# A change to a kernel

A Trainium2 kernel in raw Bass. Each change is traced through the code before it is run; then its result is given, and at the end why.

## The inputs

From the reference program:

~~~python
D_MODEL = 1024
BATCH = 1
SEQ = 512
DEPTH = 2
GRID_W = 64
CTX_LEN = 256
ROPE_BASE = 10000.0
ALPHA = (2 * DEPTH) ** 0.25
BETA = (8 * DEPTH) ** -0.25
N_EVEN = (DEPTH + 1) // 2
N_ODD = DEPTH // 2
Q_BLOCK = 128
EPS = 1e-5
NEG = -1e30
H_MLA = 8
MLA_NOPE = 64
MLA_ROPE = 32
MLA_V = 64
MLA_Q_LORA = 384
MLA_KV_LORA = 256
H_RET = 4
RET_DK = 128
RET_DV = 128
RET_CHUNK = 128
AB_IN = MLA_Q_LORA + MLA_KV_LORA + MLA_ROPE + 2 * H_RET * RET_DK + 2 * H_RET * RET_DV
AB_MIX = H_MLA * MLA_V + H_RET * RET_DV
H_M = 8
M_DK = 64
M_DV = 128
M_CHUNK = 64
CONV_W = 3
M_IN = 2 * H_M * M_DK + 2 * H_M * M_DV + 4 * H_M
M_MIX = H_M * M_DV
D_FF = -(-8 * D_MODEL // (3 * 256)) * 256
kernel_name = 'hybrid_mla_retention_mlstm_dit'
_drawn_inputs = setup_inputs
def setup_inputs(seed: int = 0) -> dict:
    key = jax.random.key(seed)
    ks = jax.random.split(key, 24)
    f32 = jnp.float32
    D = D_MODEL
    def nrm(k, shape, s):
        return s * jax.random.normal(k, shape, f32)
    ret_base = jnp.log1p(-(2.0 ** (-5.0 - jnp.arange(H_RET, dtype=f32))))
    f_lin = jnp.linspace(3.0, 6.0, H_M, dtype=f32)
    zeros_h = jnp.zeros((H_M,), f32)
    gate_base = jnp.stack([zeros_h, f_lin, zeros_h, f_lin])
    return {
        'x': nrm(ks[0], (BATCH, SEQ, D), 1.0),
        'c': nrm(ks[1], (BATCH, D), 1.0),
        'ctx': nrm(ks[2], (BATCH, CTX_LEN, D), 1.0),
        'c_ctx': nrm(ks[3], (D,), 1.0),
        'mod_w': nrm(ks[4], (DEPTH, D, 6 * D), 0.5 * D ** -0.5),
        'mod_b': nrm(ks[5], (DEPTH, 6 * D), 0.02),
        'ln_g': 1.0 + nrm(ks[6], (DEPTH, 2, D), 0.02),
        'ln_b': nrm(ks[7], (DEPTH, 2, D), 0.02),
        'ffn_w_in': nrm(ks[8], (DEPTH, D, 2 * D_FF), D ** -0.5),
        'ffn_w_out': nrm(ks[9], (DEPTH, D_FF, D), BETA * D_FF ** -0.5),
        'ab_w_in': nrm(ks[10], (N_EVEN, D, AB_IN), D ** -0.5),
        'mla_q_norm': 1.0 + nrm(ks[11], (N_EVEN, MLA_Q_LORA), 0.02),
        'mla_w_uq': nrm(ks[12], (N_EVEN, MLA_Q_LORA, H_MLA * (MLA_NOPE + MLA_ROPE)), MLA_Q_LORA ** -0.5),
        'mla_kv_norm': 1.0 + nrm(ks[13], (N_EVEN, MLA_KV_LORA), 0.02),
        'mla_w_ukv': nrm(ks[14], (N_EVEN, MLA_KV_LORA, H_MLA * (MLA_NOPE + MLA_V)), MLA_KV_LORA ** -0.5),
        'ret_log_decay': ret_base * (1.0 + nrm(ks[15], (N_EVEN, 2, H_RET), 0.05)),
        'ab_w_out': nrm(ks[16], (N_EVEN, AB_MIX, D), BETA * AB_MIX ** -0.5),
        'm_w_in': nrm(ks[17], (N_ODD, D, M_IN), D ** -0.5),
        'm_conv_w': nrm(ks[18], (N_ODD, CONV_W, 2 * H_M * M_DK), CONV_W ** -0.5),
        'm_conv_b': nrm(ks[19], (N_ODD, 2 * H_M * M_DK), 0.02),
        'm_gate_b': gate_base[None] + nrm(ks[20], (N_ODD, 4, H_M), 0.1),
        'm_norm_g': 1.0 + nrm(ks[21], (N_ODD, M_MIX), 0.02),
        'm_w_out': nrm(ks[22], (N_ODD, M_MIX, D), BETA * M_MIX ** -0.5),
    }
def setup_inputs(seed=0):
    import zlib
    import numpy as np
    out = dict(_drawn_inputs(seed))
    spreads = {}
    factors = {'ctx': 3.534,
     'c_ctx': 2.898,
     'mod_b': 4.931,
     'mla_q_norm': 8.0,
     'mla_w_uq': 8.0,
     'mla_kv_norm': 8.0,
     'mla_w_ukv': 3.29,
     'ret_log_decay': 3.245,
     'm_conv_b': 8.0,
     'm_norm_g': 8.0}
    for name, (base, spread) in spreads.items():
        noise = np.random.default_rng([zlib.crc32(name.encode()), seed]).standard_normal(out[name].shape)
        drawn = base * np.exp(spread * noise) if base else spread * noise
        out[name] = __import__('jax').numpy.asarray(drawn.astype(out[name].dtype))
    for name, factor in factors.items():
        out[name] = (out[name] * factor).astype(out[name].dtype)
    return out
~~~

## The kernel

This version passes the check below. Parts that the changes do not touch are left out, as marked.

~~~python
from contextlib import ExitStack
import numpy as np
import concourse.bass as bass
from concourse import mybir
F32 = mybir.dt.float32
F32R = mybir.dt.float32r
ALU = mybir.AluOpType
ACT = mybir.ActivationFunctionType
AX = mybir.AxisListType
P = 128
D = 1024
KD = D // P
# ... lines 13 to 15 left out
LT = LAT // P
# ... lines 17 to 26 left out
H_M, M_DK, M_DV = 8, 64, 128
# ... lines 28 to 31 left out
UNIT = 1024
# ... lines 33 to 42 left out
V_QN, V_KVN, V_CW, V_CB, V_NG = 80, 83, 85, 109, 117
# ... lines 44 to 78 left out
    for first in range(0, P, ROPE):
# ... lines 80 to 87 left out
def build(nc, x, c, ctx, c_ctx, mod_w, mod_b, ln_g, ln_b, ffn_w_in, ffn_w_out, ab_w_in, mla_q_norm, mla_w_uq,
# ... lines 89 to 98 left out
    def sem(name):
        return es.enter_context(nc.semaphore(name))
# ... lines 101 to 113 left out
    epsc = sb("epsc", [P, 1])
# ... lines 115 to 166 left out
    _, wsp_out0 = under(("wsp_out0_pad", [P, 320], F32), ("wsp_out0", [P, 2, 2, UNIT], F32R))
# ... lines 168 to 181 left out
    oT_a, hb = under(("oT_a", [P, KD // 2, LAT], F32R), ("hb", [P, LT, D], F32))
# ... lines 183 to 189 left out
    mv = sb("mv", [P, TT, H_M, M_DV + 1], at=m1)
    hlo1 = under(("hlo1", [P, KD, T], F32R))
    hlo1_raw = under(("hlo1_raw", [P, KD, T], F32))
    mo_b = sb("mo_b", [P, LT, H_M // 2 * M_DV], at=m1)
    pe_b = sb("pe_b", [P, 2, 2, LAT], at=m1)
    qs_b = sb("qs_b", [P, 2, LAT], at=m1)
    hbt = sb("hbt", [P, 2, 2, 2, M_DV], at=m1)
# ... lines 197 to 215 left out
    _, wsp_out1 = under(("wsp_out1_pad", [P, 816], F32), ("wsp_out1", [P, 2, 2, UNIT], F32R))
    mst = sb("mst", [P, LT * H_M, 6], at=ph)
    mmv = sb("mmv", [P, LT * H_M, 2], at=ph)
    mrs = sb("mrs", [P, LT * H_M], at=ph)
    dab = sb("dab", [P, 2, 2, 2], at=ph)
    st_b = sb("states_b", [P, 2, LT, M_DV + 1], at=ph)
    sb("wlo_rest", [P, 2 * UNIT + 1 - (LT * H_M * 9 + 8 + 2 * LT * (M_DV + 1))], at=ph)
# ... lines 223 to 225 left out
    st_a = sb("states_a", [P, 2, LT, M_DV + 1], at=ph)
    oT_b = under(("oT_b", [P, 2, LAT], F32R))
    mo_a = sb("mo_a", [P, LT, H_M // 2 * M_DV], at=ph)
    dcol = sb("dcol", [P, 2, 2, LT], at=ph)
    pe_, qs, stt_, mo = (pe_a, pe_b), (qs_a, qs_b), (st_a, st_b), (mo_a, mo_b)
# ... lines 231 to 265 left out
    STAGES = (("mod00", KD), ("mod01", KD), ("in0", N_IN0), ("mod03", KD), ("mod04", KD), ("mod02", KD), ("mod10", KD),
              ("mod11", KD), ("mod05", KD), ("mod14", KD), ("mod15", KD), ("out0", N_OUT), ("ffn0", N_FFN), ("mod12", KD), ("mod13", KD), ("in1", N_IN1),
              ("out1", N_OUT), ("ffn1", N_FFN))
    NB = {}
# ... lines 270 to 291 left out
    NT = (T, LAT)
# ... lines 293 to 303 left out
    landed = [sem(f"landed{i}") for i in range(RING)]
    consts_in, tabs_in, x_in, wq_in, wkv_in, gate_in = (sem(s) for s in ("consts_in", "tabs_in", "x_in", "wq_in", "wkv_in", "gate_in"))
    unit_done = sem("unit_done")
    vec_T, vec_ev, scol_ok, xT_mm, xT_ev = (sem(s) for s in ("vec_T", "vec_ev", "scol_ok", "xT_mm", "xT_ev"))
    mod_row, mod_T = sem("mod_row"), sem("mod_T")
    mod_ev = sem("mod_ev")
    input_full, input_hi, input_lo, xa_done, gains_ok = (sem(s) for s in ("input_full", "input_hi", "input_lo", "xa_done", "gains_ok"))
    ln_sub, ln_subp = sem("ln_sub"), sem("ln_subp")
    ip_ev, sq_made, rms_mm, rms_ln, rms_ready, cq_norm = (sem(s) for s in ("ip_ev", "sq_made", "rms_mm", "rms_ln", "rms_ready", "cq_norm"))
    rope_mm, rope_ev, rope_done, rg_ready = (sem(s) for s in ("rope_mm", "rope_ev", "rope_done", "rg_ready"))
    strip_in, strip_exp = sem("strip_in"), sem("strip_exp")
    ret_s, ret_p, ret_o, ret_ev, ret_var, ret_rstd = (sem(s) for s in ("ret_s", "ret_p", "ret_o", "ret_ev", "ret_var", "ret_rstd"))
    mp_mm, mp_ev, mrope_mm, mrope_ev, mrope_done, qr_cp = (sem(s) for s in ("mp_mm", "mp_ev", "mrope_mm", "mrope_ev", "mrope_done", "qr_cp"))
    att_s, att_nmx, att_exp, att_t, att_tA, att_tB, att_o, att_n = (sem(s) for s in ("att_s", "att_nmx", "att_exp", "att_t", "att_tA", "att_tB", "att_o", "att_n"))
    oT_mm, oT_hi, oT_ev, z_ev = sem("oT_mm"), sem("oT_hi"), sem("oT_ev"), sem("z_ev")
    ln_sq, ln_sum1, ln_sum2, ln_mm, ln_mean, ln_var, ln_rstd, ln_norm, x_new = (sem(s) for s in ("ln_sq", "ln_sum1", "ln_sum2", "ln_mm", "ln_mean", "ln_var", "ln_rstd", "ln_norm", "x_new"))
    z_hi, z_lo, z_cols, late_gate = (sem(s) for s in ("z_hi", "z_lo", "z_cols", "late_gate"))
    hi_made, lo_made, ffn_tile, silu_done, h_done, uhi_done, ulo_done = (sem(s) for s in ("hi_made", "lo_made", "ffn_tile", "silu_done", "h_done", "uhi_done", "ulo_done"))
    kr_hi, qk_hi, qk_lo, att_r, att_p = (sem(s) for s in ("kr_hi", "qk_hi", "qk_lo", "att_r", "att_p"))
    gate_hi, gate_lo, gate_zero = (sem(s) for s in ("gate_hi", "gate_lo", "gate_zero"))
    gate_mm, gate_ev, f_ev, conv_done, silu_ev, vg_ev, pad_ok = (sem(s) for s in ("gate_mm", "gate_ev", "f_ev", "conv_done", "silu_ev", "vg_ev", "pad_ok"))
# ... lines 325 to 330 stand in the diff
    b_in, zg_made, mg_made, zc_dve, zc_pool, fin_rstd = (sem(s) for s in ("b_in", "zg_made", "mg_made", "zc_dve", "zc_pool", "fin_rstd"))
    fin_scaled, fin_pool, fin_dve = sem("fin_scaled"), sem("fin_pool"), sem("fin_dve")
    dve_step, act_step, pool_step = sem("dve_step"), sem("act_step"), sem("pool_step")
    F_COLS = [0, P, 2 * P, 3 * P, 4 * P, C_KR] + [C_RQ + P * i for i in range(4)] + [C_RK + P * i for i in range(4)]
    NF = len(F_COLS)
    RET_TILES = [(j, 0) for j in range(TT)] + [(j, 1) for j in range(LT, TT)]
    ATT_LAG = 3
    def paT_at(j, seg):
        return (j * LAT, LAT) if seg == 0 else (TT * LAT + (j - LT) * CTX, CTX)
    def ret_off(j, seg):
        return j * LAT if seg == 0 else TT * LAT + (j - LT) * CTX
    NP = H_M // 2
# ... lines 343 to 350 left out
    M_SCALE, R_SCALE, A_SCALE = M_DK ** -0.5, RET_D ** -0.5, DQ ** -0.5
# ... lines 352 to 374 left out
    NORM_ENDS = (2, 4, 6, 8)
# ... lines 376 to 378 left out
    def _(sp):
# ... lines 380 to 393 left out
        for f, c0 in enumerate(F_COLS):
# ... lines 395 to 426 left out
        for m in range(KD):
            n = NB["out0"] + m
            slot_free(n)
            unit(n, view(n % RING, KD), w_out[:, :, m * P:(m + 1) * P])
        def ffn_units(l):
            first = NB[f"ffn{l}"]
# ... lines 433 to 435 left out
            for third, (j0, nj) in enumerate(THIRDS):
                start = 0
                if third == 0:
                    for s in range(4):
                        slot_free(first + s)
                        c0 = (j0 + s // 2) * P + (s % 2) * D_FF
                        n = (first + s) % RING
                        unit(n, view(n, KD), w_up[:, :, c0:c0 + P])
                    start = 1
                with sp.Fori(start, nj // 2) as it:
                    for s in range(4):
                        sp.wait_ge(lo_made, it * 4 + (U + s - RING + 1))
                        n = (first + s) % RING
                        unit(n, view(n, KD), w_up[:, :, bass.ds(it * (2 * P) + ((j0 + s // 2) * P + (s % 2) * D_FF), P)])
                U += 2 * nj
                with sp.Fori(0, 2) as it:
                    for s in range(4):
                        sp.wait_ge(lo_made, it * 4 + (U + s - RING + 1))
                        n = (first + s) % RING
# ... lines 455 to 471 left out
        for m in range(KD):
            n = NB["out1"] + m
# ... lines 474 to 477 left out
        for by, t, q in FIN_OUT:
            made[by] += 1
            sp.wait_ge(fin_dve if by == "d" else fin_pool, made[by])
            cols = slice(512 * q, 512 * (q + 1))
            sp.dma_start(out[0, t * P:(t + 1) * P, cols], orow[:, t, cols]).then_inc(out_st, 16)
        sp.wait_ge(out_st, 16 * len(FIN_OUT))
    @block.tensor
    def _(pe):
# ... lines 486 to 492 left out
        def mod_rows(l, g, pair, first=0, end=KD):
# ... lines 494 to 500 left out
        def mod_rows_stacked(l, g, bank, first=0, end=KD):
# ... lines 502 to 557 left out
        def feature_chunk(f, ks):
            hi = DQ if f == 5 else P
            split_unit("in0", f)
            for k in ks:
                if f < 2:
                    pe.wait_ge(input_lo, k + 1)
                w_hi, w_lo = (wsp_in0[:, a, f % 2, k * P:k * P + hi] for a in range(2))
# ... lines 565 to 594 left out
        def token_major(stage, i0, banks, wsp, h_hi, h_lo, ready, between=()):
            for q in range(4):
                i = i0 + q
                split_unit(stage, i)
                for k in (2 * q, 2 * q + 1):
                    w_hi, w_lo = (wsp[a][:, i % 2, 512 * (k % 2):512 * (k % 2) + 512] for a in range(2))
                    for t, b in banks:
                        if k == 0:
                            ready(b)
                        cols = slice(t * P, (t + 1) * P)
                        mm = three(half(b), ((h_hi[:, k, cols], w_hi), (h_lo[:, k, cols], w_lo)), k == 0, k == KD - 1)
# ... lines 606 to 619 left out
        def ret_scores(h):
            pe.wait_ge(rope_done, 6 + h)
            for i, (j, seg) in enumerate(RET_TILES):
# ... lines 623 to 664 left out
        for m, (kind, i) in enumerate(MLA):
# ... lines 666 to 700 left out
        def att_scores(it):
# ... lines 702 to 709 left out
            tq = slice(t * P, (t + 1) * P)
# ... lines 711 to 755 left out
                if k == ATT_MOD_STEP - 1:
                    mod_columns(*ATT_MODS[q], half(7))
        def turn_chunk(l, c, source):
            for t in range(NT[l] // P):
                mm = pe.transpose(oT_bank(l, c)[:, t * P:(t + 1) * P], source(c, t), ident)
            mm.then_inc(oT_mm, 1)
        def m_source(c, t):
            return mo[c // 4][:, t, c % 4 * P:(c % 4 + 1) * P]
        def out_projection(l, source, h_lo, wsp):
# ... lines 765 to 772 stand in the diff
            for m in range(KD):
                if m < 4:
                    pe.wait_ge(oT_ev, KD * l + (5 + m if l == 0 else 2 * m + 1))
                else:
                    pe.wait_ge(z_ev, ZB[l] + m - 3)
                split_unit(f"out{l}", m)
                for k in range(KD):
                    if m == 0:
                        pe.wait_ge(oT_ev, KD * l + k + 1)
                    w_hi, w_lo = (wsp[:, a, m % 2, k * P:(k + 1) * P] for a in range(2))
                    mm = project(op_pair(m), w_hi, w_lo, out_hi(l, k), h_lo[:, k, :], k == 0, k == KD - 1, SEGS[l])
                mm.then_inc(unit_done, 1)
        def ln_sums(i):
            l = i // 2
            for q, (src, ready, count) in enumerate(((s1, ln_sum1, i + 1), (s2, ln_sum2, KD * (i + 1)))):
# ... lines 788 to 791 left out
        def ffn(l):
            U, J = FB[l], JB[l]
            z0 = ZB[l] + KD
            for third, (j0, nj) in enumerate(THIRDS):
                def tile(s, k, hi, lo, last):
                    return project(PS[s], w_part(s, 0)[:, k * P:(k + 1) * P], w_part(s, 1)[:, k * P:(k + 1) * P], hi, lo, k == 0, last, SEGS[l])
                def late_tile(s, k):
                    ws = slice(k * P, (k + 1) * P)
# ... lines 800 to 860 left out
        out_projection(0, lambda c, t: rg[:, t, (c - 4) * P:(c - 3) * P],
                       hx[:, 1], wsp_out0)
# ... lines 863 to 868 left out
        def m_chunk(f, k):
            w_hi, w_lo = (w[:, f % 2, k * P:(k + 1) * P] for w in (whi1, wlo1))
            return project(PS[f % 3], w_hi, w_lo, hT1[:, k, :], hlo1[:, k, :], k == 0, k == KD - 1,
# ... lines 872 to 956 left out
        def m_scores(p):
            pe.wait_ge(mexp, 4 * p + 4)
            for c in range(LT):
                for b in range(2):
                    rows, cols = slice(M_DK * b, M_DK * (b + 1)), slice(c * P, (c + 1) * P)
# ... lines 962 to 976 left out
        def m_values(i):
# ... lines 978 to 984 left out
            cols = slice(c * P, (c + 1) * P)
# ... lines 986 to 998 left out
            mm.then_inc(m_o, 1)
# ... lines 1000 to 1002 left out
        for p in range(1, NP + 1):
# ... lines 1004 to 1018 left out
            if p == NP:
                for c in range(4):
                    if c % 2 == 0:
                        pe.wait_ge(mn_done, c // 2 + 1)
# ... lines 1023 to 1048 left out
    def _(act):
        steps = 0
        def step(ins):
            nonlocal steps
            steps += 1
            ins.then_inc(act_step, 1)
            act.wait_ge(act_step, steps)
# ... lines 1056 to 1068 left out
        def split_high(stage, i, w_hi, width=UNIT):
            n = NB[stage] + i
            act.wait_ge(landed[n % RING], 16 * (n // RING + 1))
            if i >= 2:
                act.wait_ge(unit_done, UB[stage] + i - 1)
            act.activation(w_hi[:, i % 2, :], ring[:, n % RING, :], ACT.Copy).then_inc(hi_made, 1)
        def next_input(i, hi, raw, scale, bias, ready, first, split=None):
            segs = ALL_SEGS if i < 3 else SEGS[1]
            split_after = {0: (0, 1), 2: (6, 7)}.get(i)
            for k in range(KD):
                act.wait_ge(ready, first + k + 1)
                for a, b, v in segs:
                    ins = act.activation(raw[:, k, a:b], xT[:, k, a:b], ACT.Identity, bias=bias(k, v), scale=scale(k, v))
                ins.then_inc(input_full, 1)
                act.wait_ge(input_full, KD * i + k + 1)
                act.activation(hi[:, k, 0:b], raw[:, k, 0:b], ACT.Copy).then_inc(input_hi, 1)
# ... lines 1085 to 1089 left out
        next_input(0, hx[:, 0], hx_raw[:, 1], lambda k, v: modc[:, 0, 1, k, v:v + 1], lambda k, v: modc[:, 0, 0, k, v:v + 1],
                   xT_ev, 0,
                   lambda i: split_high("in0", i, wsp_in0[:, 0]))
        def strips(h):
            b, lgf, lgb = h % 2, h, H_RET + h
            act.wait_ge(strip_in, 2 * h + 1)
            act.activation(strip[:, b, 0:REL_W], strip[:, b, 0:REL_W], ACT.Exp, scale=lgc[:, 0, lgf:lgf + 1])
            act.activation(strip[:, b, REL_W:], rel[:, 0:S2_W], ACT.Exp, scale=lgc[:, 0, lgf:lgf + 1], bias=lgc[:, 2, lgf:lgf + 1])
            act.activation(stripb, stripb, ACT.Exp, scale=lgc[:, 1, lgb:lgb + 1]).then_inc(strip_exp, 1)
        def strips_end(h):
            lgb = H_RET + h
            act.wait_ge(strip_in, 2 * h + 2)
            act.activation(stripb[:, 0:S2_W], rel[:, 0:S2_W], ACT.Exp, scale=lgc[:, 1, lgb:lgb + 1],
                           bias=lgc[:, 3, lgb:lgb + 1]).then_inc(strip_exp, 1)
        def inverse_rms(i, k):
            act.wait_ge(rms_mm, i + 1)
            act.activation(rms[:, i, :], PS[3][:, 0:T], ACT.Ln, scale=1.0 / (k * P), bias=epsc[:, :]).then_inc(rms_ln, 1)
            act.wait_ge(rms_ln, i + 1)
            act.activation(rms[:, i, :], rms[:, i, :], ACT.Exp, scale=-0.5).then_inc(rms_ready, 1)
        act.wait_ge(eps_ok, 1)
        for f in range(NF):
            split_high("in0", f + 2, wsp_in0[:, 0])
# ... lines 1112 to 1121 left out
            act.activation(dst, src, ACT.Copy).then_inc(ip_ev, 1)
# ... lines 1123 to 1127 left out
        split_high("in0", NF + 2, wsp_in0[:, 0])
        strips_end(0)
        for i in range(NF + 3, NF + 6):
            split_high("in0", i, wsp_in0[:, 0])
        for i in range(3):
            act.activation(rv[:, 2 * i:2 * i + 2, :], PS[i][:, :].rearrange("p (t d) -> p t d", t=2), ACT.Copy).then_inc(ip_ev, 1)
        split_high("in0", NF + 6, wsp_in0[:, 0])
        strips(1)
        split_high("in0", NF + 7, wsp_in0[:, 0])
        strips_end(1)
        act.wait_ge(unit_done, UB["in0"] + NF + 8)
        for i, b in enumerate((0, 1, 3)):
            act.activation(rg[:, 2 * i:2 * i + 2, :], PS[b][:, :].rearrange("p (t d) -> p t d", t=2), ACT.Silu).then_inc(rg_ready, 1)
        def ret_copy(h):
            act.wait_ge(ret_o, h + 1)
            for seg, (a, b) in enumerate(((0, LT), (LT, TT))):
                ins = act.activation(rv[:, a:b, h * RET_D:(h + 1) * RET_D],
                                     half(4 + 2 * (h % 2) + seg)[:, 0:(b - a) * P].rearrange("p (t d) -> p t d", d=P), ACT.Copy)
# ... lines 1146 to 1154 left out
        def att_high(h):
            ks_, qs_ = kss[h % 2], qss[h % 2]
            act.wait_ge(qr_cp, h + 1)
            if h < 2:
                act.activation(ks_[NOPE:DQ, 0, :], krope[NOPE:DQ, :], ACT.Copy).then_inc(kr_hi, 1)
            else:
                act.wait_ge(att_s, TT * (h - 1))
            act.activation(ks_[0:NOPE, 0, :], kh[0:NOPE, h, :], ACT.Copy)
            act.activation(qs_[0:DQ, 0, :], qh[0:DQ, h, :], ACT.Copy).then_inc(qk_hi, 1)
        for m, (kind, i) in enumerate(MLA):
            if m == 3:
                act.wait_ge(ret_var, 1)
                step(act.activation(rrs[:, :], rmv[:, :, 1], ACT.Ln, bias=epsc[:, :]))
                act.activation(rrs[:, :], rrs[:, :], ACT.Exp, scale=-0.5).then_inc(ret_rstd, 1)
            act.wait_ge(mp_mm, m + 1)
            pair = mla_pair(m)
            if kind == "q_rope":
                ins = act.activation(qrope[:, i, :], pair[:, 0:T], ACT.Copy, scale=A_SCALE)
            elif kind == "values":
                ins = act.activation(va[:, 2 * i:2 * i + 2, :], pair[:, :].rearrange("p (t d) -> p t d", t=2), ACT.Copy)
            else:
                dst, scale = (qh, A_SCALE) if kind == "q_nope" else (kh, 1.0)
                for j in range(2):
                    ins = act.activation(dst[0:NOPE, 2 * i + j, :], pair[NOPE * j:NOPE * (j + 1), 0:T], ACT.Copy, scale=scale)
# ... lines 1179 to 1181 left out
        def att_exponent(it):
# ... lines 1183 to 1186 left out
            act.activation(probs(it)[:, a:T], PS[it % 2][:, a:T], ACT.Exp, bias=nmx[:, it:it + 1],
                           accum_out=den[:, 0, it:it + 1]).then_inc(att_exp, 1)
        def att_copy(it):
# ... lines 1190 to 1194 left out
            act.activation(dst, PS[2][:, 0:LAT].rearrange("p (j q) -> p j q", q=P), ACT.Copy).then_inc(att_tA, 1)
# ... lines 1196 to 1209 left out
        def layer_norm(i):
            l, nt = i // 2, NT[i // 2]
            act.activation(lnr[:, 0:1], epsc[:, :], ACT.Ln)
            act.wait_ge(ln_mm, 2 * i + 1)
            sums = ln_pairs(i)[0][:, 0:nt]
            act.activation(lnm[:, 0:nt], sums, ACT.Copy, scale=1.0 / D)
            act.activation(s1[:, 0:nt], sums, ACT.Square, scale=1.0 / D).then_inc(ln_mean, 1)
            act.wait_ge(ln_var, i + 1)
            step(act.activation(lnr[:, 0:nt], s2[:, 0:nt], ACT.Ln))
            act.activation(lnr[:, 0:nt], lnr[:, 0:nt], ACT.Exp, scale=-0.5).then_inc(ln_rstd, 1)
# ... lines 1220 to 1223 left out
        def late_high(l, m):
            act.wait_ge(z_ev, ZB[l] + m + 1)
            for a, b, v in SEGS[l]:
                ins = act.activation(zhi[:, m, a:b], xT[:, m, a:b], ACT.Copy, scale=gain[:, 2 * l, 0, m, v:v + 1])
            ins.then_inc(z_hi, 1)
        def ffn_split(l, u, s, width, n_of):
            act.wait_ge(landed[(NB[f"ffn{l}"] + s) % RING], n_of)
            if not isinstance(u, int) or u - 3 + TILE_CREDIT > 0:
                act.wait_ge(ffn_tile, u + (TILE_CREDIT - 3))
# ... lines 1233 to 1243 stand in the diff
                    act.wait_ge(att_n, H_MLA)
                if l == 0:
                    ins = act.activation(out_hi(l, c)[:, 0:nt], op_pair(c)[:, 0:nt] if c >= 4 else att[:, c, 0:nt], ACT.Copy)
# ... lines 1247 to 1252 stand in the diff
                else:
                    ffn_split_static(l, m + 2 - KD, UNIT)
                if m == 0:
                    act.wait_ge(gains_ok, 2 * l + 1)
                late_high(l, m)
                ln_square(2 * l, m)
            act.wait_ge(unit_done, UB[f"out{l}"] + KD)
            ffn_split_static(l, 2, UNIT)
            ffn_split_static(l, 3, UNIT)
            layer_norm(2 * l)
        def ffn(l):
            nt, first = NT[l], NB[f"ffn{l}"]
# ... lines 1265 to 1268 left out
            def late_silu(j):
                act.wait_ge(late_gate, 2 * l + j + 1)
                for a, b, v in SEGS[l]:
                    ins = act.activation(sg[:, j, a:b], sg[:, j, a:b], ACT.Silu, bias=late_c[:, j, 1, 2 * v + 1:2 * v + 2])
                ins.then_inc(silu_done, 1)
            def late_u(j):
                act.wait_ge(h_done, JB[l] + j + 1 + H_CREDIT)
                act.activation(hidden(0, j)[0][:, 0:nt], hu[:, j, 0:nt], ACT.Copy).then_inc(uhi_done, 1)
# ... lines 1277 to 1287 left out
            for third, (j0, nj) in enumerate(THIRDS):
# ... lines 1289 to 1292 left out
                def high(it, jj):
# ... lines 1294 to 1296 left out
                    act.activation(dst, hu[:, jj, 0:nt], ACT.Copy).then_inc(uhi_done, 1)
                with act.Fori(0 if third else 1, nj // 2 - 1) as it:
                    for jj in range(2):
                        for q in range(2):
                            s = 2 * jj + q + 2
                            split(it * 4 + (FT[l] + V + s), s % 4, UNIT, it * 16 + 16 * ((first + V + s) // RING + 1))
                        silu(it, jj)
                        high(it, jj)
                last = nj // 2 - 1
                for jj in range(2):
                    for q in range(2):
                        v = V + 4 * last + 2 * jj + q + 2
                        split_static(v, UNIT if jj == 0 else nj * P)
                    silu(last, jj)
                    high(last, jj)
                V += 2 * nj
                for m in range(KD):
# ... lines 1314 to 1317 left out
                    if third == 2:
                        ln_square(2 * l + 1, m)
                    if third == 2 and l == 1:
                        if m == 0:
                            act.dma_start(bfin[:, :], ln_b[1, 1].partition_broadcast(P)).then_inc(b_in, 16)
                        if m == KD - 2:
                            act.activation(fs[:, 32:33], epsc[:, :], ACT.Sqrt)
                        g = V_LG + KD * 3 + m
                        act.activation(zfin[:, m, :], xT[:, m, 0:LAT], ACT.Copy, scale=vcol[:, g:g + 1]).then_inc(zg_made, 1)
                V += KD
# ... lines 1328 to 1333 stand in the diff
        act.dma_start(wgr[:, :, :], m_w_in[0].rearrange("(k p) n -> p k n", p=P)[:, :, C_MG:C_MG + 4 * H_M]).then_inc(gate_in, 16)
        for g in range(4):
            act.dma_start(gb[32 * g:32 * g + H_M, :], m_gate_b[0, g].unsqueeze(1)).then_inc(gate_in, 16)
        act.dma_start(selr[0:NROW, :], consts[0:NROW, K_SEL:K_SEL + SEL_W]).then_inc(gate_in, 16)
        from_norm(1, hT1, hlo1_raw, lambda i: split_high("in1", i, whi1))
        act.wait_ge(gate_in, 16 * 6)
        act.wait_ge(gate_zero, 1)
        for g in range(4):
            ins = act.activation(wg[:, 0, :, 32 * g:32 * g + H_M], wgr[:, :, H_M * g:H_M * (g + 1)], ACT.Copy)
        ins.then_inc(gate_hi, 1)
        split_high("in1", 2, whi1)
        act.wait_ge(gate_mm, 1)
        for g, dst in enumerate((li, gt, li, gt)):
            act.activation(dst[0:H_M, g // 2, :], PS[3][32 * g:32 * g + H_M, 0:T], ACT.Identity,
                           bias=gb[32 * g:32 * g + H_M, :]).then_inc(gate_ev, 1)
        def conv_in(f):
            if f >= 2:
                split_high("in1", f + 2, whi1)
# ... lines 1352 to 1356 left out
            ins = act.activation(cpad[:, f % 2, 1:1 + LAT], PS[f % 3][:, 0:LAT], ACT.Copy)
            if f >= 4:
                ins = act.activation(cpad[:, f % 2, LAT + 3:T + 3], PS[f % 3][:, LAT:T], ACT.Copy)
            ins.then_inc(f_ev, 1)
        def conv_out(f):
            act.wait_ge(conv_done, f + 1)
            bias = vcol[:, V_CB + f:V_CB + f + 1]
            if f < 4:
                act.activation(mq[:, f, :], cacc[:, f % 2, 0:LAT], ACT.Silu, bias=bias).then_inc(silu_ev, 1)
            else:
                act.activation(mk[:, f - 4, 0:LAT], cacc[:, f % 2, 0:LAT], ACT.Silu, bias=bias)
                act.activation(mk[:, f - 4, LAT:T], cacc[:, f % 2, LAT + 2:T + 2], ACT.Silu, bias=bias).then_inc(silu_ev, 1)
        conv_in(0)
        split_high("in1", 3, whi1)
        act.wait_ge(ls_in, 1)
        step(act.activation(lf[0:H_M, :, :], gbc[0:H_M, :, :], ACT.Exp))
        act.activation(lf[0:H_M, :, :], lf[0:H_M, :, :], ACT.Ln, bias=onec[0:H_M, :]).then_inc(ls_ln, 1)
# ... lines 1374 to 1379 left out
        split_high("in1", 10, whi1)
        act.wait_ge(floor_in, 1)
        act.activation(gbc[0:H_M, :, 0:LAT], gbc[0:H_M, :, 0:LAT], ACT.Exp, scale=-1.0).then_inc(floor_ok, 1)
# ... lines 1383 to 1387 left out
        step(act.activation(qr[0:H_M, :, :], qr[0:H_M, :, :], ACT.Exp))
        act.wait_ge(row_zero, 2)
        act.activation(qx[0:H_M, :, :], qr[0:H_M, :, :], ACT.Copy).then_inc(qx_hi, 1)
        act.wait_ge(rows_ok, 1)
        act.activation(nx[0:H_M, :, :], negm[0:H_M, :, :], ACT.Copy).then_inc(nx_hi, 1)
        act.activation(selx[0:NROW, 0:SEL_W // (T - LAT), LAT:T], selr[0:NROW, :].rearrange("p (k n) -> p k n", n=T - LAT),
                       ACT.Copy).then_inc(sel_ok, 1)
        pairs = (((2, 2), (0, 0), (1, 1)), ((2, 0), (1, 3), (0, 2)))
        for g in range(2):
            for i in range(11 if g == 0 else 14, 14 + 4 * g):
                split_high("in1", i, whi1)
            for i, b in pairs[g]:
                for q in range(2):
                    ins = act.activation(mv[:, 2 * i + q, 4 * g:4 * g + 4, 0:M_DV],
                                         half(2 * b + q).rearrange("p (h d) -> p h d", h=4), ACT.Copy)
                ins.then_inc(vg_ev, 1)
        def out_gates(g):
            act.wait_ge(unit_done, UB["in1"] + 20 + 4 * g)
            for t in range(LT):
                ins = act.activation(mo[g][:, t, :], half(4 * g + t), ACT.Sigmoid)
                if t % 2:
                    ins.then_inc(vg_ev, 1)
        for i in range(18, 22):
            split_high("in1", i, whi1)
        out_gates(0)
        split_high("in1", 22, whi1)
        act.wait_ge(tr_ev, 3)
        def m_inverse_std(i):
            act.wait_ge(mvar, i + 1)
            cols = slice(LT * NORM_ENDS[i - 1] if i else 0, LT * NORM_ENDS[i])
            step(act.activation(mrs[:, cols], mmv[:, cols, 1], ACT.Ln, bias=epsc[:, :]))
            act.activation(mrs[:, cols], mrs[:, cols], ACT.Exp, scale=-0.5).then_inc(mrstd, 1)
        def m_exps(p, b):
            h = 2 * p + b
            act.wait_ge(m_mb, h + 1)
            if p >= 2:
                act.wait_ge(m_o, LT * (p - 1))
            for d in range(2):
                for c in range(LT):
                    cols = slice(c * P, (c + 1) * P)
                    ins = act.activation(pe_[p % 2][:, b, d, cols], half(d)[:, cols], ACT.Exp, bias=acol[:, d, c, h:h + 1])
                ins.then_inc(mexp, 1)
        m_exps(0, 0)
        split_high("in1", 23, whi1)
        m_exps(0, 1)
        out_gates(1)
        for p in range(1, NP + 1):
            i = LT * (p - 1)
            if p < NP:
                m_exps(p, 0)
            if p >= 2:
# ... lines 1439 to 1445 stand in the diff
        for i, k in enumerate(FIN_POOL):
            act.activation(mgf[:, i, :], half(4), ACT.Copy, scale=again[:, KD * 3 + k:KD * 3 + k + 1]).then_inc(mg_made, 1)
        act.activation(lnm[:, 0:LAT], half(4), ACT.Copy).then_inc(ln_mean, 1)
        act.wait_ge(ln_var, 4)
        act.activation(fs[:, 16:20], fs[:, 12:16], ACT.Sqrt).then_inc(ln_rstd, 1)
        act.wait_ge(fin_rstd, 1)
        for t, q in FIN_ACT:
            act.wait_ge(out_mm, LT * q + t + 1)
            act.activation(orow[:, t, 512 * q:512 * (q + 1)], fin_bank(t, q), ACT.Copy, scale=fs[:, 20 + t:21 + t]).then_inc(fin_scaled, 1)
    @block.vector
    def _(dve):
        steps = 0
        def step(ins):
            nonlocal steps
            steps += 1
            ins.then_inc(dve_step, 1)
            dve.wait_ge(dve_step, steps)
# ... lines 1463 to 1465 left out
        dve.memset(epsc[:, :], EPS).then_inc(eps_ok, 1)
# ... lines 1467 to 1497 left out
        def low_chunk(i, k, hi, lo, raw):
            n = T if i < 3 else LAT
            dve.wait_ge(input_hi, KD * i + k + 1)
            dve.tensor_tensor(lo[:, k, 0:n], raw[:, k, 0:n], hi[:, k, 0:n].bitcast(F32), ALU.subtract).then_inc(input_lo, 1)
        for k in range(KD):
            low_chunk(0, k, hx[:, 0], hx[:, 1], hx_raw[:, 1])
        def gains(i):
            l, g0 = ((0, 3), (1, 0), (1, 3))[i]
            for v in range(2):
                sc, sh = modc[:, l, g0 + 1, :, v], modc[:, l, g0, :, v]
                dve.tensor_tensor(gain[:, i, 0, :, v], sc, vcol[:, V_LG + KD * i:V_LG + KD * (i + 1)], ALU.mult)
                step(dve.tensor_tensor(gain[:, i, 1, :, v], sc, vcol[:, V_LB + KD * i:V_LB + KD * (i + 1)], ALU.mult))
# ... lines 1510 to 1517 left out
        step(ins)
# ... lines 1519 to 1523 left out
        def rope(r, bank, X, tab, tmp, lo, hi, mm, ev, done):
            dve.wait_ge(mm, r + 1)
            dve.tensor_tensor(tmp[lo:hi, :], bank[lo:hi, :], tab[lo:hi, 1, :], ALU.mult).then_inc(ev, 1)
            step(dve.tensor_tensor(X, X, tab[lo:hi, 0, :], ALU.mult))
# ... lines 1528 to 1542 left out
        def strips_mask(h):
# ... lines 1544 to 1546 left out
            step(dve.scalar_tensor_tensor(stripb, rel[:, :], far, stripb, ALU.is_le, ALU.mult))
            dve.tensor_tensor(a, a, stripb, ALU.add).then_inc(strip_in, 1)
        def strips_sum(h):
            dve.wait_ge(strip_exp, 2 * h + 2)
            step(dve.tensor_tensor(strip[:, h % 2, REL_W:], strip[:, h % 2, REL_W:], stripb[:, 0:S2_W], ALU.add))
# ... lines 1552 to 1558 left out
        def ret_weigh(h):
            if h >= 2:
                dve.wait_ge(ret_o, h - 1)
            for i, (j, seg) in enumerate(RET_TILES):
# ... lines 1563 to 1591 left out
        step(ins)
# ... lines 1593 to 1598 left out
        def ret_norm(first, count):
            items = [(i, rg[:, i % TT, (i // TT) * P:(i // TT + 1) * P], rv[:, i % TT, (i // TT) * P:(i // TT + 1) * P])
                     for i in range(first, first + count)]
            for i, gate, o in items:
                ins = dve.scalar_tensor_tensor(gate, o, rmv[:, i, 0:1], gate, ALU.subtract, ALU.mult)
            step(ins)
            for i, gate, o in items:
                ins = dve.tensor_scalar(gate, gate, rrs[:, i:i + 1], None, ALU.mult)
        def att_low(h):
# ... lines 1608 to 1613 left out
            dve.tensor_tensor(qs_[0:DQ, 1, :], qh[0:DQ, h, :], qs_[0:DQ, 0, :].bitcast(F32), ALU.subtract).then_inc(qk_lo, 1)
# ... lines 1615 to 1629 left out
        def att_inverse(it):
            dve.wait_ge(att_exp, it + 1)
            dve.reciprocal(den[:, 1, it:it + 1], den[:, 0, it:it + 1]).then_inc(att_r, 1)
# ... lines 1633 to 1682 left out
        def layer_norm(i, parts=None, between=None):
# ... lines 1684 to 1688 left out
            def centre(k):
                dve.tensor_tensor(xT[:, k, 0:nt], xT[:, k, 0:nt], lnm[:, 0:nt], ALU.subtract).then_inc(ln_sub, 1)
# ... lines 1691 to 1734 left out
        def late_rest(l, j):
            nt, (hi, lo) = NT[l], hidden(0, j)
            dve.wait_ge(uhi_done, JB[l] + j + 1 + U_CREDIT)
            dve.tensor_tensor(lo[:, 0:nt], hu[:, j, 0:nt], hi[:, 0:nt].bitcast(F32), ALU.subtract).then_inc(ulo_done, 1)
        def out_projection(l, in_lo):
            nt = NT[l]
            for c in range(KD):
                dve.wait_ge(oT_hi, KD * l + c + 1)
                hi = out_hi(l, c)[:, 0:nt].bitcast(F32)
                if l == 0:
                    ins = dve.tensor_tensor(in_lo[:, c, 0:nt], op_pair(c)[:, 0:nt] if c >= 4 else att[:, c, 0:nt], hi, ALU.subtract)
                else:
                    ins = dve.scalar_tensor_tensor(in_lo[:, c, 0:nt], oT_bank(l, c)[:, 0:nt], vcol[:, V_NG + c:V_NG + c + 1], hi,
                                                   ALU.mult, ALU.subtract)
                ins.then_inc(oT_ev, 1)
            for v in range(2 - l):
                g_at, b_at = NT[l] + 2 * v, NT[l] + 2 * v + 1
                g_, b_ = gain[:, 2 * l, 0, :, v], gain[:, 2 * l, 1, :, v]
                step(dve.tensor_scalar(zhi[:, :, g_at], g_, -1.0, None, ALU.mult))
                step(dve.tensor_copy(zhi[:, :, b_at], b_))
                dve.scalar_tensor_tensor(zlo[:, :, g_at], g_, -1.0, zhi[:, :, g_at].bitcast(F32), ALU.mult, ALU.subtract)
                ins = dve.tensor_tensor(zlo[:, :, b_at], b_, zhi[:, :, b_at].bitcast(F32), ALU.subtract)
            ins.then_inc(z_cols, 1)
            for m in range(KD):
                dve.wait_ge(unit_done, UB[f"out{l}"] + m + 1)
                dve.wait_ge(xa_done, KD * 2 * l + m + 1)
                z_update(l, 2, m, op_pair(m))
                if m >= 1:
                    late_low(l, m - 1)
                    ln_sum(2 * l, m - 1, ZB[l] + m)
            late_low(l, KD - 1)
            ln_sum(2 * l, KD - 1, ZB[l] + KD)
            parts = {3: late_gates, 4: late_values, 5: late_product, 7: late_rest}
            layer_norm(2 * l, (hhi, hlo, hlo_raw), between=lambda k: parts[k](l, 0) if k in parts else None)
            for part in (late_gates, late_values, late_product, late_rest):
                part(l, 1)
        def final_norm():
            dve.wait_ge(ln_mm, 7)
            for k in range(FIN_POOL[0]):
# ... lines 1774 to 1785 left out
                if k == 3:
                    dve.wait_ge(ln_rstd, 4)
                    dve.reciprocal(fs[:, 20:24], fs[:, 16:20]).then_inc(fin_rstd, 1)
            dve.wait_ge(fin_rstd, 1)
            dve.wait_ge(b_in, 16)
            for t, q in FIN_DVE:
                dve.wait_ge(out_mm, LT * q + t + 1)
                cols = slice(512 * q, 512 * (q + 1))
                dve.scalar_tensor_tensor(orow[:, t, cols], fin_bank(t, q), fs[:, 20 + t:21 + t], bfin[:, cols],
                                         ALU.mult, ALU.add).then_inc(fin_dve, 1)
        def ffn(l):
            nt = NT[l]
            V, J, z0 = 0, JB[l], ZB[l] + KD
            for third, (j0, nj) in enumerate(THIRDS):
                with dve.Fori(0 if third else 1, nj // 2) as it:
                    for jj in range(2):
# ... lines 1802 to 1808 left out
                        dve.tensor_tensor(lo, hu[:, jj, 0:nt], hi.bitcast(F32), ALU.subtract).then_inc(ulo_done, 1)
# ... lines 1810 to 1822 left out
            if l == 0:
                layer_norm(1, (hT1, hlo1, hlo1_raw))
                dve.wait_ge(gate_hi, 1)
                for g in range(4):
                    ins = dve.tensor_tensor(wg[:, 1, :, 32 * g:32 * g + H_M], wgr[:, :, H_M * g:H_M * (g + 1)],
                                            wg[:, 0, :, 32 * g:32 * g + H_M].bitcast(F32), ALU.subtract)
# ... lines 1829 to 1834 left out
        out_projection(0, hx[:, 1])
# ... lines 1836 to 1839 left out
        def conv(f):
# ... lines 1841 to 1847 left out
            step(dve.tensor_scalar(y, cpad[:, f % 2, 1:1 + w], tap(1), None, ALU.mult))
            step(dve.scalar_tensor_tensor(y, cpad[:, f % 2, 0:w], tap(0), y, ALU.mult, ALU.add))
            dve.scalar_tensor_tensor(y, cpad[:, f % 2, 2:2 + w], tap(2), y, ALU.mult, ALU.add).then_inc(conv_done, 1)
        dve.wait_ge(ls_ln, 1)
        step(dve.scalar_tensor_tensor(b_, z_, 0.0, b_, ALU.min, ALU.subtract))
        def scan(dst, src, d, op, init):
            for a, b in ((LAT, T), (0, LAT)):
                sl = slice(a, b) if d == 0 else slice(b - 1, a - 1 if a else None, -1)
                step(dve.tensor_tensor_scan(dst[0:H_M, d, sl], src[0:H_M, d, sl], src[0:H_M, d, sl], init, op, ALU.bypass))
                last = T - 1 if d == 0 else LAT
                init = dst[0:H_M, d, last:last + 1]
# ... lines 1859 to 1863 left out
        step(dve.tensor_tensor(li[0:H_M, :, :], li[0:H_M, :, :], g_, ALU.subtract))
# ... lines 1865 to 1873 left out
        later = slice(P, LAT), slice(0, LAT - P)
        first = slice(0, P), slice(LAT - P, LAT)
        sent = slice(0, LAT - P), slice(P, LAT)
        unsent = slice(LAT - P, LAT), slice(0, P)
# ... lines 1878 to 1880 left out
        for d in range(2):
            at_ctx = gt[0:H_M, d, ctx_end[d]:ctx_end[d] + 1]
            e3 = ends[d].unsqueeze(2).broadcast_to((H_M, LT - 1, P))
            dve.tensor_tensor(by_tile(wr[0:H_M, d, sent[d]]), by_tile(li[0:H_M, d, sent[d]]), e3, ALU.subtract)
            dve.tensor_scalar(wr[0:H_M, d, LAT:T], li[0:H_M, d, LAT:T], at_ctx, None, ALU.subtract)
            ins = dve.memset(wr[0:H_M, d, unsent[d]], 0.0)
        ins.then_inc(wr_in, 1)
        for d in range(2):
# ... lines 1889 to 1891 left out
            ins = dve.tensor_scalar(qr[0:H_M, d, first[d]], negm[0:H_M, d, first[d]], at_ctx, None, ALU.add)
        ins.then_inc(qr_in, 1)
        dve.wait_ge(qx_hi, 1)
        dve.tensor_tensor(qx[SPLIT_ROW:NROW, :, :], qr[0:H_M, :, :], qx[0:H_M, :, :].bitcast(F32), ALU.subtract).then_inc(qx_lo, 1)
        dve.wait_ge(nx_hi, 1)
        dve.tensor_tensor(nx[SPLIT_ROW:NROW, :, :], negm[0:H_M, :, :], nx[0:H_M, :, :].bitcast(F32), ALU.subtract).then_inc(nx_lo, 1)
# ... lines 1898 to 1923 left out
        def m_states(p):
            dve.wait_ge(m_u, p + 1)
            for n in range(LT):
                for d in range(2):
                    bank, at = (half(2 + d), (M_DV + 1) * n) if n < LT - 1 else (half(0), (M_DV + 1) * d)
                    new = bank[:, at:at + M_DV + 1]
# ... lines 1930 to 1935 left out
                if n < LT - 1:
                    step(ins)
            ins.then_inc(m_st, 1)
        def m_denominators(i):
            p, c = divmod(i, LT)
            dve.wait_ge(m_o, i + 1)
            den_ = out_bank(i)[:, :].rearrange("p (b n) -> p b n", b=2)[:, :, M_DV:2 * M_DV + 2:M_DV + 1]
            dd = dab[:, i % 2, :, :]
            floor = fcol[:, :, c, 2 * p:2 * p + 2].rearrange("p d b -> p b d")
            step(dve.scalar_tensor_tensor(dd, den_, -1.0, floor, ALU.mult, ALU.max))
            step(dve.tensor_tensor(dd, dd, den_, ALU.max))
            step(dve.reciprocal(dd, dd))
            for b in range(2):
                at = 512 * b
                ins = dve.tensor_scalar(hbt[:, i % 2, b, 0, :], out_bank(i)[:, at:at + M_DV], dd[:, b, 0:1], None, ALU.mult)
            step(ins)
            for b in range(2):
                at = 512 * b + M_DV + 1
                cols_ = slice((2 * p + b) * M_DV, (2 * p + b + 1) * M_DV)
                ins = dve.scalar_tensor_tensor(hb[:, c, cols_], out_bank(i)[:, at:at + M_DV], dd[:, b, 1:2], hbt[:, i % 2, b, 0, :],
                                               ALU.mult, ALU.add)
            ins.then_inc(m_num, 1)
        def m_stats(i):
            p, c = divmod(i, LT)
            dve.wait_ge(m_num, i + 1)
            for h in (2 * p, 2 * p + 1):
                ins = dve.bn_stats(mst[:, h * LT + c, :], hb[:, c, h * M_DV:(h + 1) * M_DV])
            return ins
        def m_aggregate(p):
            for j in range(2 * p * LT, (2 * p + 2) * LT):
                ins = dve.bn_aggr(mmv[:, j, :], mst[:, j, :])
            ins.then_inc(mvar, 1)
# ... lines 1968 to 1971 left out
        for p in range(1, NP + 1):
            i = LT * (p - 1)
            if p < NP:
                m_keys(p)
            m_denominators(i)
            if p >= 2:
                step(m_stats(i - 1))
                m_aggregate(p - 2)
            if p < NP:
                m_queries(p)
            m_denominators(i + 1)
            m_stats(i)
            if p < NP:
                m_weigh(p)
            m_denominators(i + 2)
            m_stats(i + 1)
            if p < NP:
                m_states(p)
            m_denominators(i + 3)
# ... lines 1991 to 2007 stand in the diff
    @block.gpsimd
    def _(pool):
        def scale_chunk(k):
            pool.wait_ge(input_full, k + 1)
            pool.tensor_scalar(xT[:, k, 0:T], xT[:, k, 0:T], ALPHA, None, ALU.mult).then_inc(xa_done, 1)
        def residual_chunk(i, k):
            nt = NT[(i + 1) // 2]
            pool.wait_ge(input_full, KD * (i + 1) + k + 1)
            pool.tensor_scalar(xT[:, k, 0:nt], xT[:, k, 0:nt], again[:, KD * i + k:KD * i + k + 1],
                               again[:, 32 + KD * i + k:32 + KD * i + k + 1], ALU.mult, ALU.add).then_inc(xa_done, 1)
        def layer_norm(i):
            nt = NT[i // 2]
            pool.wait_ge(ln_mean, i + 1)
            for k in range(SUB_DVE, KD):
                pool.tensor_tensor(xT[:, k, 0:nt], xT[:, k, 0:nt], lnm[:, 0:nt], ALU.subtract).then_inc(ln_subp, 1)
        def split_low(stage, i, w_hi, w_lo):
            n = NB[stage] + i
            pool.wait_ge(hi_made, SB[stage] + i + 1)
            pool.tensor_tensor(w_lo[:, i % 2, :], ring[:, n % RING, :], w_hi[:, i % 2, :].bitcast(F32),
                               ALU.subtract).then_inc(lo_made, 1)
        def ffn_low(l, u, s, width):
            pool.wait_ge(hi_made, u)
            pool.tensor_tensor(w_part(s, 1)[:, 0:width], ring[:, (NB[f"ffn{l}"] + s) % RING, 0:width],
                               w_part(s, 0)[:, 0:width].bitcast(F32), ALU.subtract).then_inc(lo_made, 1)
        def out_projection(l, wsp):
            split_low(f"out{l}", 0, wsp[:, 0], wsp[:, 1])
            split_low(f"out{l}", 1, wsp[:, 0], wsp[:, 1])
            for m in range(KD):
                if m + 2 < KD:
                    split_low(f"out{l}", m + 2, wsp[:, 0], wsp[:, 1])
                else:
                    ffn_low(l, FB[l] + m + 2 - KD + 1, m + 2 - KD, UNIT)
                ln_sum(2 * l, m)
            for v in (2, 3):
                ffn_low(l, FB[l] + v + 1, v, UNIT)
            layer_norm(2 * l)
# ... lines 2044 to 2082 left out
        out_projection(0, wsp_out0)
# ... lines 2084 to 2099 left out
        for i in range(2, N_IN1):
# ... lines 2101 to 2105 left out
            if i == 14:
                pool.wait_ge(gate_mm, 1)
                pool.wait_ge(sel_ok, 1)
                pool.memset(mv[:, :, :, M_DV:M_DV + 1], 1.0).then_inc(ones_ok, 1)
# ... lines 2110 to 2113 left out
        def m_normalise(p):
            pool.wait_ge(mrstd, p + 1)
            for h in (2 * p, 2 * p + 1):
                for t in range(LT):
                    j = h * LT + t
                    dst = hb[:, t, h * M_DV:(h + 1) * M_DV]
                    ins = pool.tensor_scalar(dst, dst, mmv[:, j, 0:1], mrs[:, j:j + 1], ALU.subtract, ALU.mult)
            ins.then_inc(pool_step, 1)
            pool.wait_ge(pool_step, 1 + p)
            cols = slice(2 * p * M_DV, (2 * p + 2) * M_DV)
            gates = mo[p // 2][:, :, p % 2 * 2 * M_DV:(p % 2 + 1) * 2 * M_DV]
            pool.tensor_tensor(gates, gates, hb[:, :, cols], ALU.mult).then_inc(mn_done, 1)
        m_select(0, 1)
        for p in range(1, NP + 1):
            i = LT * (p - 1)
            if p < NP:
                m_select(p, 0)
            if p < NP:
# ... lines 2132 to 2134 left out
        out_projection(1, wsp_out1)
        ffn(1)
        for i, k in enumerate(FIN_POOL):
# ... lines 2138 to 2141 left out
        for i, (t, q) in enumerate(FIN_ACT):
            pool.wait_ge(fin_scaled, i + 1)
            cols = slice(512 * q, 512 * (q + 1))
            pool.tensor_tensor(orow[:, t, cols], orow[:, t, cols], bfin[:, cols], ALU.add).then_inc(fin_pool, 1)
# ... lines 2146 to 2165 left out
~~~

## The check

Each version is built for the chip and then run in the instruction-level simulator with its race detector on. The run must end, and the outputs must be finite and agree with the reference within bounds. A version can fail by a data race, a semaphore race, a deadlock, NaN or inf, wrong values, a read of memory that it has not written, or a refusal by the build. The simulator fills memory that was never written with NaN and refuses most reads of bytes that still belong to an earlier tile. The race detector takes semaphore waits and drains, with what follows from them, as order. Queue order serves between TensorE's matmuls and transposes, except in the row-tile case below; on another engine it does not order a compute instruction's write after an earlier compute instruction's read, whatever the distance. It also counts as data races, when nothing orders them, two engines on one PSUM bank and 32-partition quadrant, reads included; two matmuls from different row tiles of one tiling mode into one bank and quadrant; and two Pool instructions in which different Q7 cores both read or both write the same 16 partitions, the cores being counted from each operand's start partition. A wait on an engine's compute instruction covers its earlier compute instructions. Most reads of SBUF or PSUM bytes last written under another tensor's name are refused, padding included.

## Change 1, to the kernel above

~~~diff
--- before.py
+++ after.py
@@ -325,6 +325,7 @@
     ls_in, ls_ln, rows_ok, floor_in, floor_ok, tr_mm, tr_ev = (sem(s) for s in ("ls_in", "ls_ln", "rows_ok", "floor_in", "floor_ok", "tr_mm", "tr_ev"))
     row_zero, nx_hi, nx_lo, wr_in, wr_exp, qr_in, qx_hi, qx_lo, sel_ok = (sem(s) for s in ("row_zero", "nx_hi", "nx_lo", "wr_in", "wr_exp", "qr_in", "qx_hi", "qx_lo", "sel_ok"))
     m_kt, m_kw, m_mb, mexp, msel, m_qb, m_q, m_s, m_p, m_u, m_st = (sem(s) for s in ("m_kt", "m_kw", "m_mb", "mexp", "msel", "m_qb", "m_q", "m_s", "m_p", "m_u", "m_st"))
+    mstd, m_gated, m_last = sem("mstd"), sem("m_gated"), sem("m_last")
     m_o, m_num, mvar, mrstd, mn_done = (sem(s) for s in ("m_o", "m_num", "mvar", "mrstd", "mn_done"))
     eps_ok, ones_ok = sem("eps_ok"), sem("ones_ok")
     out_mm, out_st = sem("out_mm"), sem("out_st")
@@ -765,8 +766,10 @@
             for c in (rg_chunks(0) if l == 0 else range(4, KD)):
                 if l == 1 and c == 4:
                     pe.wait_ge(m_num, LT * NP)
-                if l == 1 and c % 2 == 0:
+                if l == 1 and c < KD - 2 and c % 2 == 0:
                     pe.wait_ge(mn_done, c // 2 + 1)
+                if l == 1 and c >= KD - 2:
+                    pe.wait_ge(m_last, c - KD + 3)
                 if l == 0 and c == 7:
                     pe.wait_ge(mod_ev, MOD_AT[ATT_MODS[-1]])
                 turn_chunk(l, c, source)
@@ -1233,11 +1236,9 @@
             act.activation(w_part(s, 0)[:, 0:width], ring[:, (NB[f"ffn{l}"] + s) % RING, 0:width], ACT.Copy).then_inc(hi_made, 1)
         def ffn_split_static(l, v, width):
             ffn_split(l, FT[l] + v, v % 4, width, 16 * ((NB[f"ffn{l}"] + v) // RING + 1))
-        def out_projection(l, w_hi):
+        def out_inputs(l, first, end):
             nt = NT[l]
-            split_high(f"out{l}", 0, w_hi)
-            split_high(f"out{l}", 1, w_hi)
-            for c in range(KD):
+            for c in range(first, end):
                 if c in rg_chunks(l):
                     act.wait_ge(oT_mm, turned(l, c))
                 else:
@@ -1247,6 +1248,7 @@
                 else:
                     ins = act.activation(out_hi(l, c)[:, 0:nt], oT_bank(l, c)[:, 0:nt], ACT.Copy, scale=vcol[:, V_NG + c:V_NG + c + 1])
                 ins.then_inc(oT_hi, 1)
+        def out_projection(l, w_hi):
             for m in range(KD):
                 if m + 2 < KD:
                     split_high(f"out{l}", m + 2, w_hi)
@@ -1328,6 +1330,9 @@
                 J += nj
             if l == 0:
                 layer_norm(1)
+        split_high("out0", 0, wsp_out0[:, 0])
+        split_high("out0", 1, wsp_out0[:, 0])
+        out_inputs(0, 0, KD)
         out_projection(0, wsp_out0[:, 0])
         ffn(0)
         act.wait_ge(lo_made, SB["in1"])
@@ -1439,7 +1444,22 @@
                 m_inverse_std(p - 2)
             if p < NP:
                 m_exps(p, 1)
-        m_inverse_std(NP - 1)
+        act.wait_ge(m_o, LT * NP)
+        split_high("out1", 0, wsp_out1[:, 0])
+        split_high("out1", 1, wsp_out1[:, 0])
+        out_inputs(1, 0, 4)
+        last = slice((H_M - 2) * LT, H_M * LT)
+        act.wait_ge(mvar, NP)
+        act.activation(mrs[:, last], mmv[:, last, 1], ACT.Sqrt, bias=epsc[:, :]).then_inc(mstd, 1)
+        act.wait_ge(mrstd, NP)
+        for i, h in enumerate((H_M - 2, H_M - 1)):
+            for t in range(LT):
+                act.wait_ge(m_gated, i * LT + t + 1)
+                j = h * LT + t
+                ins = act.activation(mo[1][:, t, (2 + i) * M_DV:(3 + i) * M_DV], hb[:, t, h * M_DV:(h + 1) * M_DV], ACT.Copy,
+                                     scale=mrs[:, j:j + 1])
+            ins.then_inc(m_last, 1)
+        out_inputs(1, 4, KD)
         out_projection(1, wsp_out1[:, 0])
         ffn(1)
         act.wait_ge(ln_mm, 8)
@@ -1991,17 +2011,16 @@
             m_stats(i + 2)
         step(m_stats(LT * NP - 1))
         m_aggregate(NP - 1)
-        dve.wait_ge(mrstd, NP)
-        for h in (H_M - 2, H_M - 1):
+        dve.wait_ge(mvar, NP)
+        for i, h in enumerate((H_M - 2, H_M - 1)):
             for t in range(LT):
-                j = h * LT + t
                 dst = hb[:, t, h * M_DV:(h + 1) * M_DV]
-                ins = dve.tensor_scalar(dst, dst, mmv[:, j, 0:1], mrs[:, j:j + 1], ALU.subtract, ALU.mult)
-        step(ins)
-        cols = slice((H_M - 2) * M_DV, H_M * M_DV)
-        dve.wait_ge(mn_done, NP - 1)
-        gates = mo[1][:, :, 2 * M_DV:]
-        dve.tensor_tensor(gates, gates, hb[:, :, cols], ALU.mult).then_inc(mn_done, 1)
+                dve.scalar_tensor_tensor(dst, dst, mmv[:, h * LT + t, 0:1], mo[1][:, t, (2 + i) * M_DV:(3 + i) * M_DV],
+                                         ALU.subtract, ALU.mult).then_inc(m_gated, 1)
+                if i == 0 and t == 1:
+                    last = mrs[:, (H_M - 2) * LT:H_M * LT]
+                    dve.wait_ge(mstd, 1)
+                    dve.reciprocal(last, last).then_inc(mrstd, 1)
         gains(2)
         out_projection(1, hlo_out1)
         ffn(1)
~~~

### Trace

**Step 1. The hunks in order.**
- Semaphores `mstd`, `m_gated`, `m_last` are added.
- PE `out_projection`, l=1: chunks 6 and 7 wait on `m_last` 1 and 2 in place of `mn_done` 4.
- ACT `out_projection` is cut in two. `out_inputs(l, first, end)` holds the chunk copies, and the two first `split_high` calls move to the callers.
- ACT, layer 0: the calls are laid out before `out_projection(0, ...)`.
- ACT, layer 1: `m_inverse_std(NP - 1)` goes. A wait on `m_o` 16, weight splits 0 and 1, chunks 0..3, a Sqrt into `mrs[:, 24:32]`, eight scaled copies `hb` to `mo[1]`, and chunks 4..7 come in.
- DVE tail: eight `scalar_tensor_tensor` on `hb` with `mo[1]`, plus a reciprocal on `mrs[:, 24:32]`. The `mn_done` wait and increment and the two-pass product go.

**Step 2. Semaphore counts.** `m_gated` gets 8 increments, and ACT waits for `i * LT + t + 1`: 1 first, 4 at i=0 t=3, 8 last. `m_last` gets one increment per head, on t=3. PE waits `c - KD + 3`: c=6 gives 1, c=7 gives 2. `m_source(6, t)` reads `mo[1][:, t, 256:384]`, which is the i=0 write; c=7 reads 384:512, the i=1 write. A wait on the t=3 copy covers t=0..2.
`mn_done` loses its fourth increment. The printed waits left are 1 and 2 (PE at `p == NP`) and 3 (c=4). The third comes from Pool, as the removed `dve.wait_ge(mn_done, NP - 1)` implies; Pool's calls are left out.

**Step 3. Can the two writers of `mrstd` be confused?** ACT increments it in `m_inverse_std(0..2)`, reaching 3, and DVE now adds the fourth. Pool waits `p + 1`, at most 3. DVE increments after `dve.wait_ge(mstd, 1)`, and `mstd` is incremented by an ACT instruction later than the third ACT increment. A wait on an engine's compute instruction covers its earlier compute instructions, so the fourth is always DVE's, and `act.wait_ge(mrstd, NP)` needs all four. No different increment can meet either wait.

**Step 4. DVE reads `mo[1]` with its `mn_done` wait gone: what orders the sigmoid?** `out_gates(1)` on ACT writes it before the p loop. `m_exps(3, 1)` follows on ACT and brings `mexp` to 16. PE `m_scores(3)` waits `4 * p + 4` = 16 and the last values increment `m_o` after it. DVE waited `m_o` 16 in `m_denominators(15)`. The sigmoid is therefore complete. Pool's product for p=2 touches `mo[1][:, :, 0:256]` only, and `hb` heads 4 and 5; the new accesses are columns 256:512 and heads 6 and 7. They are disjoint.

**Step 5. DVE's own order.** `m_aggregate(3)` writes `mmv` and increments `mvar` to 4, and `dve.wait_ge(mvar, NP)` covers that and every earlier DVE instruction, `bn_stats` reads of `hb` included. The Vector page says that engine's drain does not protect a read after write on the same queue, so this wait matters, and it stands. Each `dst` is its own slice, so the eight need no order among themselves.
Operands: all three tensors are SBUF fp32 at partition 0, with a `[P, 1]` scalar from `mmv`; that is legal.

**Step 6. `mrs` columns 24..31.** `last` on ACT is `slice(24, 32)`; Sqrt of variance plus eps is written after `mvar` 4. DVE inverts in place after `mstd` 1. ACT reads after `mrstd` 4. Every hop has a wait. `m_inverse_std(2)` wrote 16:24 and nothing else wrote 24:32. The value is (o − mean)·gate·rstd, the same product as before, reassociated.

**Step 7. Scaled copies.** ACT overwrites `mo[1][:, t, ...]`, which DVE read: `m_gated` closes that. ACT reads `hb` written by DVE: the same wait. PE reads after `m_last`.

**Step 8. Deadlock?** ACT order: `m_o` 16, landing of out1 units 0 and 1, `oT_mm` for c=0..3, then `mstd`. PE turns chunks 0..3 in its `p == NP` branch after `mn_done` 2, which needs `mrstd` 2, already issued on ACT. DVE produces no prerequisite of these after its halt: it gates t=0, t=1 and then waits `mstd`. Then the reciprocal frees ACT, DVE issues the remaining six, and PE turns 6 and 7. PE's c=4 needs `m_num` 16, already past on DVE. ACT's chunk 4 waits come after `m_last` is issued. No cycle.

**Step 9. The earlier split into `wsp_out1`.** The gate drops from `mvar` 4 to `m_o` 16. `hlo1` is 6144 words and the four following `m1` tensors sum to 2048 + 2048 + 1024 + 1024 = 6144, so `under` seems to overlay what is allocated next. Then `wsp_out1` starts 816 words in. `mst`, `mmv`, `mrs`, `dab` fill words 0..295, below it; `states_b` fills 296..1327 and is read by PE until `m_o` 16. DVE after `m_o` 16 still writes `hbt`, `hb`, `dab`, `mst`, `mmv`, none of them in the printed overlap. It also reads `fcol`, whose place is left out, as are the tensors of lines 223 to 225.

**Step 10. Chunks 0..3 are now copied before `hb` is finished.** `oT_a` and `hb` come from one `under` call, as pad and `wsp_out1` do, so they follow one another and do not overlap. PSUM: ACT reads `oT_bank(1, 0..3)` after `oT_mm`, in banks PE already owned while DVE used `out_bank`; the wait carries PE's own ordering.
DVE's `out_projection` writes `hlo_out1[:, 0]` after `oT_hi` 9, which ACT may have fired before its own new reads of `hb`. An overlap of `hlo_out1` with `hb` would be unordered. The allocation of `hlo_out1` is left out, so nothing printed shows such an overlap.

**Step 11. Names.** The cut `out_projection` on ACT no longer defines `nt`; its remaining lines use `split_high`, `ffn_split_static`, `late_high`, `ln_square` and no `nt`. `last` in `ffn` and `scan` is local there. Layer 0 runs splits 0, 1, chunks 0..7, then the m loop: the former order.

**Step 12. Weighing.** No printed line yields a fault. The riskiest new access is the DVE read of `mo[1]` without `mn_done`; `pe.wait_ge(mexp, 4 * p + 4)` followed by `m_o` closes it. What remains is the unseen placement of `hlo_out1` and `fcol`; if either overlapped, a data race would be met first. The forecast is a pass.

Verdict before the run: it passes the check (chance of passing: 72 in 100).

### Result

The version passed the check. It also gave the right result on a Trainium2 chip.

## Why change 1 passed

A near version failed with a data race:

~~~text
RaceCondition: Single-core race (core 0)
READ(mmv) without proper synchronization with prior op WRITE(mmv) which is DVE instruction #997, but this READ is only synchronized with DVE instructions through #996.
Prior Instruction I-12197 : DVE BNStatsAggregate wait:S[dve_step]>=169 out=[dt.float32@mmv_set+48:[[64, 128], [1, 2]]] in=[dt.float32@mst_set+144:[[192, 128], [1, 6]]] 
[cut]
~~~

From that version to this one:

~~~diff
--- before.py
+++ after.py
@@ -2012,4 +2012,5 @@
         step(m_stats(LT * NP - 1))
         m_aggregate(NP - 1)
+        dve.wait_ge(mvar, NP)
         for i, h in enumerate((H_M - 2, H_M - 1)):
             for t in range(LT):
~~~

The weakest place is the DVE tail. `m_aggregate(NP - 1)` writes `mmv`, and the next DVE instructions read `mmv[:, h * LT + t, 0:1]` as a per-partition scalar. Before the change, `dve.wait_ge(mrstd, NP)` stood between them: ACT raised the fourth `mrstd` only after `mvar`, so that wait also covered the aggregates. Moving rstd to the end of the chain removed that detour. `dve.wait_ge(mvar, NP)` now orders them, since the last aggregate increments `mvar` and a wait covers the engine's earlier instructions.

The near version lacks only this line. Its message names the write at `mmv_set+48`, from `mst_set+144`. With 2 and 6 words per entry, both give entry 24, which is head 6, t = 0: the first aggregate of `m_aggregate(3)`. The reader was synchronized only through #996, one short of #997. The reader is not named; likely it is the first `scalar_tensor_tensor`, because ACT's Sqrt has its own `act.wait_ge(mvar, NP)`.

The deciding rule is the check's: the race detector takes semaphore waits and drains as order, and none stood between the two. The Vector engine page gives the ground: its per-instruction drain does not make a same-engine read after write safe, and a statistic used as the very next scalar operand was measured stale. That page also says that one intervening instruction removed the staleness, and here seven aggregates follow the named write, so the message shows a missing order and not a stale value.

The reciprocal's hops are closed too: `mstd` before it, `mrstd` before ACT's copies.

The trace in hindsight. The forecast was right. Step 5 decided it: it tied the `mmv` reads to `dve.wait_ge(mvar, NP)` and cited the drain warning, which is exactly what the near version lacks. Step 12 ranked the `mo[1]` read as riskier; that access is closed as step 4 says.

The counts hold: `m_gated` 8, `m_last` 2, `mexp` 16, `mrs` columns 24 to 31, words 0 to 295 for the small tensors, 6144 for `hlo1`.

Steps 9 and 10 rested on the unprinted `under` and on the places of `fcol` and `hlo_out1`. The pass settles those doubts for the simulator: the earlier weight splits and chunk copies met no race.

To carry over. When a change drops a round trip through another engine, check whether that wait also ordered two instructions on one engine. A Vector instruction that takes a just-written statistic as its scalar needs, between the two, a wait that covers the producer, directly or through another engine, or an explicit drain.
